# A change to a kernel

A Trainium2 kernel in raw Bass. Each change is traced through the code before it is run; then its result is given, and at the end why.

## The inputs

From the reference program:

~~~python
D_MODEL = 1024
BATCH = 1
SEQ = 256
DEPTH = 2
CHUNK = 64
Q_BLOCK = 128
EPS = 1e-6
MASK_VALUE = -1e30
TINY = 1e-30
H_A = 4
DK_A = D_MODEL // 16
DV_A = 2 * DK_A
ROT_DIM = DK_A // 4
ROPE_THETA = 500000.0
H_B = 4
DK_B = D_MODEL // 16
DV_B = D_MODEL // 16
C_WIDTH = D_MODEL // 4
CONV_WIDTH = 3
D_MIX = H_A * DV_A + H_B * DV_B + C_WIDTH
SPLIT_SIZES = (H_A * 2 * DK_A, H_A * 2 * DK_A, H_A * DV_A,
               H_B * DK_B, H_B * DK_B, H_B * DV_B, H_B * DV_B,
               C_WIDTH, C_WIDTH, C_WIDTH)
D_IN = H_A * (4 * DK_A + DV_A) + H_B * (2 * DK_B + 2 * DV_B) + 3 * C_WIDTH
N_GROUPS = 4
EXPERTS_PER_GROUP = 8
N_EXPERTS = N_GROUPS * EXPERTS_PER_GROUP
TOP_K_INNER = 2
D_EXPERT = D_MODEL // 2
MOE_BLOCK = 256
kernel_name = "hymba_style_hybrid_diffattn_hgrn2_shortconv_hmoe"
_drawn_inputs = setup_inputs
def setup_inputs(seed: int = 0) -> dict:
    key = jax.random.key(seed)
    ks = jax.random.split(key, 24)
    f32 = jnp.float32
    def nrm(k, shape, scale):
        return jax.random.normal(k, shape, f32) * scale
    def gain(k, shape):
        return 1.0 + 0.02 * jax.random.normal(k, shape, f32)
    x = jax.random.normal(ks[0], (BATCH, SEQ, D_MODEL), f32)
    offsets = jax.random.randint(ks[1], (BATCH, 1), 0, 64, dtype=jnp.int32) * CHUNK
    positions = (offsets + jnp.arange(SEQ, dtype=jnp.int32)[None, :]).astype(jnp.int32)
    return {
        "x": x,
        "positions": positions,
        "norm_mix_g": gain(ks[2], (DEPTH, D_MODEL)),
        "w_in": nrm(ks[3], (DEPTH, D_MODEL, D_IN), D_MODEL ** -0.5),
        "attn_q_norm_g": gain(ks[4], (DEPTH, DK_A)),
        "attn_k_norm_g": gain(ks[5], (DEPTH, DK_A)),
        "lambda_q1": nrm(ks[6], (DEPTH, DK_A), 0.1),
        "lambda_k1": nrm(ks[7], (DEPTH, DK_A), 0.1),
        "lambda_q2": nrm(ks[8], (DEPTH, DK_A), 0.1),
        "lambda_k2": nrm(ks[9], (DEPTH, DK_A), 0.1),
        "attn_subln_g": gain(ks[10], (DEPTH, DV_A)),
        "hgrn_lower_bounds": nrm(ks[11], (DEPTH, H_B * DK_B), 0.5),
        "hgrn_norm_g": gain(ks[12], (DEPTH, DV_B)),
        "conv_w": nrm(ks[13], (DEPTH, CONV_WIDTH, C_WIDTH), CONV_WIDTH ** -0.5),
        "w_out": nrm(ks[14], (DEPTH, D_MIX, D_MODEL), D_MIX ** -0.5),
        "norm_ffn_g": gain(ks[15], (DEPTH, D_MODEL)),
        "router_group_w": nrm(ks[16], (DEPTH, D_MODEL, N_GROUPS), D_MODEL ** -0.5),
        "router_group_b": nrm(ks[17], (DEPTH, N_GROUPS), 0.01),
        "router_expert_w": nrm(ks[18], (DEPTH, D_MODEL, N_EXPERTS), D_MODEL ** -0.5),
        "router_expert_b": nrm(ks[19], (DEPTH, N_EXPERTS), 0.01),
        "expert_w_gate": nrm(ks[20], (DEPTH, N_EXPERTS, D_MODEL, D_EXPERT), D_MODEL ** -0.5),
        "expert_w_up": nrm(ks[21], (DEPTH, N_EXPERTS, D_MODEL, D_EXPERT), D_MODEL ** -0.5),
        "expert_w_down": nrm(ks[22], (DEPTH, N_EXPERTS, D_EXPERT, D_MODEL), D_EXPERT ** -0.5),
    }
def setup_inputs(seed=0):
    import zlib
    import numpy as np
    out = dict(_drawn_inputs(seed))
    spreads = {}
    factors = {'attn_k_norm_g': 2.931,
     'hgrn_lower_bounds': 2.819,
     'hgrn_norm_g': 4.457,
     'router_group_b': 14.993,
     'router_expert_b': 10.726,
     'lambda_q2': 3.245,
     'attn_subln_g': 3.07,
     'norm_ffn_g': 3.719}
    for name, (base, spread) in spreads.items():
        noise = np.random.default_rng([zlib.crc32(name.encode()), seed]).standard_normal(out[name].shape)
        drawn = base * np.exp(spread * noise) if base else spread * noise
        out[name] = __import__('jax').numpy.asarray(drawn.astype(out[name].dtype))
    for name, factor in factors.items():
        out[name] = (out[name] * factor).astype(out[name].dtype)
    return out
~~~

## The kernel

This version passes the check below. Parts that the changes do not touch are left out, as marked.

~~~python
import math
from contextlib import ExitStack
import numpy as np
import concourse.bass as bass
from concourse import mybir
F32 = mybir.dt.float32
I32 = mybir.dt.int32
U32 = mybir.dt.uint32
ALU = mybir.AluOpType
ACT = mybir.ActivationFunctionType
AX = mybir.AxisListType.X
ds = bass.ds
# ... lines 13 to 20 stand in the diff
        self.sem, self.per, self.credit = sem, per, credit
    def after(self, turn, n):
        return turn * self.per + (n + self.credit)
class Chain:
    def __init__(self, signal, turn):
        self.own, self.turn, self.sem, self.n = signal, turn, signal.sem, 0
    def step(self):
        self.n += 1
        return self.sem
    def last(self):
        return self.own.after(self.turn, self.n)
    def end(self):
        assert self.n == self.own.per, (self.sem, self.n, self.own.per)
def hybrid_trunk(nc, a, out):
    DEPTH, D = a["norm_mix_g"].shape
    SEQ = a["x"].shape[1]
    D_IN = a["w_in"].shape[2]
    TI = SEQ // P
    KT = D // P
    DK = a["attn_q_norm_g"].shape[1]
    DV = a["attn_subln_g"].shape[1]
    HA = 4
    HC = 2 * HA
# ... lines 44 to 49 left out
    NE = a["router_expert_w"].shape[2]
# ... lines 51 to 55 left out
    CAP = 32
    UG = 4
    GROUPS = NE // UG
    MAXX = SEQ * NK // CAP
    R = 6
    AHEAD, IN_MAPS, IN_WORK, IN_HT = R, R + 1, R + 2, R + 3
    SLOT = 4096
# ... lines 63 to 65 left out
    ctx = ExitStack()
    with ctx:
        def sb(name, shape, dt=F32):
            return ctx.enter_context(nc.sbuf_tensor(name, shape, dt))
        def sig(name, per, credit=0):
            return Signal(ctx.enter_context(nc.semaphore(name)), per, credit)
# ... lines 72 to 76 left out
        ident = sb("ident", [P, P])
        before = sb("before", [P, P])
        ones = sb("ones", [P, P])
# ... lines 80 to 91 left out
        gmix = sb("gmix", [P, DEPTH, KT])
# ... lines 93 to 101 left out
        hg = work[:, 0:6, :]
# ... lines 103 to 109 left out
        G_, Q_, KEY_, D_, Z0_ = 0, 1, 2, 3, 4
# ... lines 111 to 114 left out
        bq, bf, aq, cbT, ccT, cxT = u[:, 0, :], u[:, 1, :], u[:, 2:6, :], u[:, 10, :], u[:, 11, :], u[:, 12, :]
# ... lines 116 to 120 left out
        ob = hg[:, Z0_, :]
# ... lines 122 to 131 stand in the diff
        rt, rt2, rt3 = u[:, 9, :], u[:, 10, :], u[:, 11, :]
# ... lines 133 to 153 left out
        ssq, rstd = col(0, 2), col(4, 2)
# ... lines 155 to 159 left out
        codes, gates = col(128, 4), col(132, 4)
        xcodes = col(304, 4)
# ... lines 162 to 172 left out
        expsum = col(248, 2)
# ... lines 174 to 180 stand in the diff
                    (c_cx, 256, 0)]
        WOUT = (1, 2)
        def slots_of(i):
            return (3, 4, 5) if i % 2 == 0 else (0, 1, 2)
        FIRST = [(3, 4, 5), (0, AHEAD, IN_MAPS), (1, 2, IN_WORK), (0, AHEAD, IN_MAPS)]
        def slot(s):
            if s == IN_MAPS:
                return maps[:, :, :].rearrange("p m n -> p (m n)")
            if s == IN_WORK:
                return work[:, 0:8, :].rearrange("p m n -> p (m n)")
            return ring[:, s, :]
        def down_tiles(s, half_in_ht=False):
            tiles = slot(s).rearrange("p (j n) -> p j n", j=4)
            early = hT[:, :, :].rearrange("p (j k) t -> p j (k t)", j=2)
            return [(early if half_in_ht and j < 2 else tiles)[:, j, :] for j in range(4)]
        def loads(s, i):
            if s == IN_HT:
# ... lines 198 to 215 stand in the diff
        qk_sq, qk_ok = sig("qk_sq", 2), sig("qk_ok", 2)
        qkt_ps, qkt_sb = sig("qkt_ps", 4), sig("qkt_sb", 4)
# ... lines 218 to 220 left out
        gate_sum, gate_rec, gate_ok = sig("gate_sum", 1), sig("gate_rec", 1), sig("gate_ok", 1)
# ... lines 222 to 228 stand in the diff
        top_e, exp_e, picks_ok = sig("top_e", 1), sig("exp_e", 1), sig("picks_ok", 1)
        rank_ps, routed = sig("rank_ps", 1), sig("routed", 1)
        class Experts:
            def __init__(self, t, full):
# ... lines 233 to 237 left out
                self.ye_ps, self.ye_act, self.ye_dve = sig(t + "ye_ps", 4, 2), sig(t + "ye_act", 4), sig(t + "ye_dve", 4)
# ... lines 239 to 244 stand in the diff
        OVERLAPPED = [("up", 0), ("up", 1), ("down", 0), ("up", 2), ("down", 1), ("up", 3), ("down", 2), ("down", 3)]
        GU_BANK = (4, 6)
        def settle(e):
            e.sem_inc(settled.sem, 1)
        def extra_groups(e, l):
            e.wait_ge(routed.sem, routed.after(l, 1))
            settle(e)
# ... lines 252 to 259 stand in the diff
        def by_feature(name):
            return a[name].rearrange("l (p k) -> p l k", k=KT)
        @block.sync
        def _(e):
            def mixer_section(l, n):
                c0, width, s = SECTIONS[n]
# ... lines 266 to 275 stand in the diff
            mixer_section(0, 1)
            for n, name in enumerate(("lambda_q1", "lambda_k1", "lambda_q2", "lambda_k2")):
                e.dma_start(lamv[:, n, :, :], rows(name)).then_inc(params_in.sem, 16)
# ... lines 279 to 290 left out
            for l in range(DEPTH):
                w_out = a["w_out"][l:l + 1].rearrange("l (k p) n -> p (l k) n", k=KT)
                def part(full, s, ex, n):
                    if n < 2:
                        src = a[("expert_w_gate", "expert_w_up")[n]][l:l + 1, ds(ex, 1)].rearrange("l e (p k) n -> p (l e k n)", k=KT)
                        e.dma_start(slot(s), src).then_inc(full[s].sem, 16)
                    else:
                        src = a["expert_w_down"][l:l + 1, ds(ex, 1)].rearrange("l e (p j) n -> p (l e j) n", p=P)
                        e.dma_start(slot(s).rearrange("p (j n) -> p j n", j=4), src).then_inc(full[s].sem, 16)
# ... lines 300 to 302 left out
                def unit(full, S, turn, i, ex):
                    sg, su, sd = slots_of(i)
                    e.wait_ge(S.gu_ps.sem, S.gu_ps.after(turn, i - 1))
                    part(full, sg, ex, 0)
                    part(full, su, ex, 1)
                    e.wait_ge(S.ye_ps.sem, S.ye_ps.after(turn, i - 1))
                    part(full, sd, ex, 2)
# ... lines 310 to 357 left out
                count, prior = extra_groups(e, l)
                with e.If(count > 0):
                    with e.Fori(0, count) as t:
                        e.wait_ge(main.x_added.sem, main.x_added.after(l * GROUPS + GROUPS - 1, 0))
                        for i in range(UG):
                            ex = e.value_load(xinfo[0:1, l:l + 1, ds(t * UG + (2 + i), 1)], min_val=0, max_val=NE - 1)
# ... lines 364 to 386 stand in the diff
                    y, t = (v.rearrange("p (c t) -> p c t", c=2) for v in (cxT, tap))
                    G.tensor_tensor(y[:, :, back:SEQ], y[:, :, back:SEQ], t[:, :, 0:SEQ - back], ALU.add).then_inc(c.step(), 1)
# ... lines 389 to 439 left out
        def _(e):
# ... lines 441 to 445 left out
            def transposed_rows(i, rows):
                for half in range(2):
# ... lines 448 to 454 stand in the diff
                        for i in range(TI):
                            last = T.matmul(bank[half][:, k * P:k * P + P], h[:, i, 4 * half + k, :], sel[:, i, :],
# ... lines 457 to 465 stand in the diff
                        e.wait_ge(S.full[sg].sem, loaded(sg, i))
                        e.wait_ge(S.full[su].sem, loaded(su, i))
# ... lines 468 to 481 left out
                    early = order is OVERLAPPED and i == UG - 1
                    if early:
                        e.wait_ge(S.full[IN_HT].sem, loaded(IN_HT, i))
                    down = down_tiles(sd, early)
                    for j in range(4):
                        for q in range(4):
# ... lines 488 to 504 stand in the diff
                    return ring[:, s, 0:KT * width].rearrange("p (k n) -> p k n", k=KT)
# ... lines 506 to 510 left out
                def project_columns(W, b, pair):
                    for c in range(2):
                        for k in range(KT):
                            c0 = pair * 256 + c * P
                            last = T.matmul(bank[b][:, c * SEQ:c * SEQ + SEQ], W[:, k, c0:c0 + P], hT[:, k, :],
# ... lines 516 to 522 stand in the diff
                        left, right = hg[:, KEY_, :], hg[:, Q_, :]
# ... lines 524 to 566 left out
                e.wait_ge(ht_sb.sem, ht_sb.after(l, 4))
                if l == 0:
                    e.wait_ge(rows_in.sem, 32)
# ... lines 570 to 575 stand in the diff
                project_rows(W, 7, 1)
                proj_read(2)
                level(0)
                W = section(2)
# ... lines 580 to 700 left out
                def turn_loaded(g):
                    return lambda s, i: ring_full[s].after(l, 16 * (loads(s, UG - 1) + i // 2 - 1)) + g * 32
                with e.Fori(1, GROUPS - 1) as g:
                    experts(main, l * GROUPS + g, IN_TURN, slots_of, turn_loaded(g))
                count, prior = extra_groups(e, l)
                with e.If(count > 0):
# ... lines 707 to 719 stand in the diff
                        A(sil[i % 2], bank[GU_BANK[i % 2]][:, 0:P], ACT.Exp, scale=-1.0).then_inc(S.gu_exp.sem, 1)
                        continue
                    e.wait_ge(S.ye_ps.sem, S.ye_ps.after(turn, i + 1))
                    for q in range(2):
                        last = A(ye[CAP * i:CAP * i + CAP, 2 * P * q:2 * P * q + 2 * P], bank[5][CAP * q:CAP * q + CAP, 0:2 * P], ACT.Copy)
                    last.then_inc(S.ye_act.sem, 1)
            for l in range(DEPTH):
                def row_squares(n, i):
                    if n:
                        e.wait_ge(sums_ok.sem, sums_ok.after(l, n))
                    A(x_junk, x[:, i, :], ACT.Square, accum_out=ssq[:, i:i + 1]).then_inc(sums_ok.sem, 1)
# ... lines 731 to 737 stand in the diff
# ... lines 738 to 745 left out
                    zv, dv, gv = (t.rearrange("p (b o t) -> p b o t", o=2, t=LEVELS[n]) for t in (Z, hg[:, D_, :], hg[:, G_, :]))
# ... lines 747 to 753 stand in the diff
# ... lines 754 to 771 left out
                def oa_squares(i):
# ... lines 773 to 775 left out
                    for hd in range(HA):
# ... lines 777 to 787 stand in the diff
                    A(sinb[:, :, :], ang.rearrange("p (i n) -> p i n", i=TI), ACT.Sin)
# ... lines 789 to 798 stand in the diff
                A(hg[:, G_, :], hg[:, G_, :], ACT.Ln)
                A(hg[:, Z0_, :], hg[:, Z0_, :], ACT.Ln, scale=1.0 / LN_CUT).then_inc(hg_act.sem, 1)
# ... lines 801 to 819 left out
# ... lines 820 to 826 stand in the diff
                copy_out(11)
# ... lines 828 to 864 left out
                count, prior = extra_groups(e, l)
                with e.If(count > 0):
# ... lines 867 to 873 stand in the diff
            TT, TS, STT = V.tensor_tensor, V.tensor_scalar, V.scalar_tensor_tensor
# ... lines 875 to 902 left out
            def rotations():
# ... lines 904 to 927 left out
                TS(turn_n, angc, math.pi, -2 * math.pi, ALU.is_gt, ALU.mult).then_inc(prol.step(), 1)
                e.wait_ge(prol.sem, prol.last())
# ... lines 930 to 938 stand in the diff
                    TS(gat[:, i, :], iota[:, :], codes[:, i:i + 1], gates[:, i:i + 1], ALU.is_equal, ALU.mult).then_inc(c.step(), 1)
# ... lines 940 to 945 left out
# ... lines 946 to 952 stand in the diff
                for half in range(2):
# ... lines 954 to 959 stand in the diff
                        e.wait_ge(S.gu_exp.sem, S.gu_exp.after(turn, i + 1))
                        TS(r, sil[i % 2], 1.0, None, ALU.add).then_inc(c.step(), 1)
# ... lines 962 to 971 left out
                    e.wait_ge(S.ye_ps.sem, S.ye_ps.after(turn, i + 1))
# ... lines 973 to 983 stand in the diff
                    other = list(between)
                    m = sums.shape[1]
                    v, vh, w = rs_v[:, 0:m], rs_h[:, 0:m], rs_w[:, 0:m]
                    TS(v, sums, 1.0 / n, EPS, ALU.mult, ALU.add).then_inc(c.step(), 1)
                    TS(vh, sums, -0.5 / n, -0.5 * EPS, ALU.mult, ALU.add).then_inc(c.step(), 1)
                    if other:
                        other.pop(0)()
                    e.wait_ge(c.sem, c.last())
                    TS(dst.bitcast(I32), v.bitcast(I32), -0.5, float(0x5F3759DF), ALU.mult, ALU.add).then_inc(c.step(), 1)
                    for _ in range(3):
                        if other:
                            other.pop(0)()
                        e.wait_ge(c.sem, c.last())
                        TT(w, dst, dst, ALU.mult).then_inc(c.step(), 1)
                        e.wait_ge(c.sem, c.last())
                        TT(w, w, vh, ALU.mult).then_inc(c.step(), 1)
                        e.wait_ge(c.sem, c.last())
                        STT(dst, w, 1.5, dst, ALU.add, ALU.mult).then_inc(c.step(), 1)
                    e.wait_ge(c.sem, c.last())
                def normed(i):
                    return TS(h[:, i, :, :], x[:, i, :].rearrange("p (c k) -> p k c", k=KT), rstd[:, i:i + 1], None, ALU.mult)
                def take_transposed(n, gain):
                    i, half = n % 4 // 2, n % 2
                    e.wait_ge(ht_ps.sem, ht_ps.after(l, n + 1))
# ... lines 1008 to 1022 stand in the diff
                        xs = x[:, i, half * 512:half * 512 + 512]
                        TT(xs, bank[2 * i + half][:, :], xs, ALU.add).then_inc(x_mixed.sem, 1)
                def start_of_layer():
# ... lines 1026 to 1033 left out
                    TS(subs, table[:, l, 10:11], -1.0, 1.0, ALU.mult, ALU.add).then_inc(c.step(), 1)
                    e.wait_ge(c.sem, c.last())
# ... lines 1036 to 1046 stand in the diff
                    e.wait_ge(hg_act.sem, hg_act.after(l, 2))
# ... lines 1048 to 1170 left out
                def oa_finish(i):
# ... lines 1172 to 1175 left out
                    TT(v, bank[(5, 7)[i]][:, :].rearrange("p (h d) -> p h d", d=DV),
                       rs.unsqueeze(2).to_broadcast([P, HA, DV]), ALU.mult).then_inc(c.step(), 1)
                    e.wait_ge(c.sem, c.last())
# ... lines 1179 to 1185 stand in the diff
                start_of_layer()
# ... lines 1187 to 1306 left out
                def extra_units():
# ... lines 1308 to 1334 left out
                    TT(xsum[0:1, :], xsum[0:1, :], fgrp[0:1, 0:1], ALU.add).then_inc(routed.sem, 1)
# ... lines 1336 to 1351 stand in the diff
       "expert_w_gate", "expert_w_up", "expert_w_down"]
# ... lines 1353 to 1368 left out
~~~

## The check

Each version is built for the chip and then run in the instruction-level simulator with its race detector on. The run must end, and the outputs must be finite and agree with the reference within bounds. A version can fail by a data race, a semaphore race, a deadlock, NaN or inf, wrong values, a read of memory that it has not written, or a refusal by the build. The simulator fills memory that was never written with NaN and refuses most reads of bytes that still belong to an earlier tile.

## Change 1, to the kernel above

~~~diff
--- before.py
+++ after.py
@@ -13,8 +13,9 @@
 P = 128
 CONSTS = 47
 IDENT_MADE = 13
-DVE_M = 224
+DVE_M = 225
 DVE_G = 24
+DVE_LAST = 26
 POOL_M = 2
 class Signal:
     def __init__(self, sem, per, credit=0):
@@ -122,10 +123,13 @@
         egate = hg[:, D_, :]
         xg = u[:, 2:4, :].rearrange("p a (k c) -> p (a k) c", c=P)
         ye = u[:, 4:6, :].rearrange("p a n -> p (a n)")
+        ye_last = u[:, 10, 0:2 * P]
         sel = u[:, 6, 0:TI * P].rearrange("p (i c) -> p i c", i=TI)
         gat = u[:, 6, TI * P:2 * TI * P].rearrange("p (i c) -> p i c", i=TI)
         gtmp = u[:, 7, 0:TI * P].rearrange("p (i c) -> p i c", i=TI)
         gatT = u[:, 7, TI * P:2 * TI * P]
+        spread, spreadT = gtmp, u[:, 7, 0:TI * P]
+        gat_both = u[:, 7, :]
         sil, silr, actv = ([u[:, b, n * P:n * P + P] for b in (8, 12)] for n in range(3))
         actT = [u[:, b, 3 * P:4 * P] for b in (8, 12)]
         smf = sm[:, :, :].rearrange("p m n -> p (m n)")
@@ -174,7 +178,10 @@
         warm = col(250, 1)
         rs_v, rs_h, rs_w = col(256, 16), col(272, 16), col(288, 16)
         subgl = sb("subgl", [P, DV])
-        bank = [ctx.enter_context(nc.psum_tensor(f"bank{i}", [P, 512], F32)) for i in range(8)]
+        rstd_row = sb("rstd_row", [P, SEQ])
+        diag = hg[:, Q_, 0:TI * P].rearrange("p (i t) -> p i t", i=TI)
+        psum = ctx.enter_context(nc.psum_tensor("psum", [P, 8, 512], F32))
+        bank = [psum[:, i, :] for i in range(8)]
         c_aq, c_ak, c_av, c_bq, c_bi, c_cb, c_cx = 0, 512, 1024, 1536, 2048, 2560, 3072
         assert c_cx + CW == D_IN
         SECTIONS = [(c_bq, 512, 3), (c_aq, 512, 4), (c_ak, 512, 5), (c_av, 512, 0), (c_bi, 512, 1), (c_cb, 512, 2),
@@ -198,18 +205,23 @@
                 return 1
             before = sum(s == at for _, _, at in SECTIONS) + sum(s == at for at in WOUT)
             return before + sum(s in FIRST[at] for at in range(i + 1))
-        x_in, pos_in, rows_in, out_done = sig("x_in", 0), sig("pos_in", 0), sig("rows_in", 0), sig("out_done", 0)
+        x_in = [sig(f"x_in{i}", 0) for i in range(TI)]
+        pos_in, rows_in, out_done = sig("pos_in", 0), sig("rows_in", 0), sig("out_done", 0)
         const_ok = sig("const_ok", CONSTS)
         settled = sig("settled", 0)
         dve_p = sig("dve_p", 0)
         pro_dve, pro_act, pro_pe = sig("pro_dve", 3), sig("pro_act", 0), sig("pro_pe", 0)
         gain_in, params_in, router_in = sig("gain_in", 0), sig("params_in", 0), sig("router_in", 0)
-        ring_full = [sig(f"ring_full{s}", 16 * (loads(s, UG - 1) + (2 * (GROUPS - 1) if s < R else 0)))
+        ring_full = [sig(f"ring_full{s}", 16 * (loads(s, UG - 1) + (2 * (GROUPS - 1) if s < R else 0) - (s in slots_of(UG - 1)[1:])))
                      for s in range(R + 4)]
+        up_half = [sig(f"up_half{n}", 16) for n in range(2)]
+        down_half = [sig(f"down_half{n}", 16) for n in range(2)]
+        gate_ps, tail_ps, tail_added = sig("gate_ps", 1), sig("tail_ps", TI), sig("tail_added", TI)
         xring_full = [sig(f"xring_full{i}", 32) for i in range(R)]
         dve_m = sig("dve_m", DVE_M)
-        sums_ok, h_ok, ht_ps, ht_sb = sig("sums_ok", 4), sig("h_ok", 4), sig("ht_ps", 8), sig("ht_sb", 8)
-        proj_ps, proj_sb = sig("proj_ps", 13), sig("proj_sb", 13)
+        sums_ok, h_ok, ht_ps, ht_sb = sig("sums_ok", 4), sig("h_ok", 2), sig("ht_ps", 8), sig("ht_sb", 8)
+        rstd_ok, row_ps, row_sb = sig("rstd_ok", 1), sig("row_ps", 1), sig("row_sb", 1)
+        proj_ps, cols_sb, proj_sb = sig("proj_ps", 13), sig("cols_sb", 2), sig("proj_sb", 11)
         hg_dve, hg_act, hg_qk = sig("hg_dve", 2), sig("hg_act", 3), sig("hg_qk", 1)
         z_diff, z_exp, z_ok = sig("z_diff", 8), sig("z_exp", 8), sig("z_ok", 8)
         lev_ps, lev_sb = sig("lev_ps", 9), sig("lev_sb", 9)
@@ -222,7 +234,7 @@
         gate_exp, ob_ps, ob_sq = sig("gate_exp", 1), sig("ob_ps", 1), sig("ob_sq", 1)
         ob_ok, obt_ps, obt_sb = sig("ob_ok", 1), sig("obt_ps", 1), sig("obt_sb", 1)
         pool_m = sig("pool_m", POOL_M)
-        conv_in, taps_ok = sig("conv_in", 1), sig("taps_ok", 1)
+        conv_scaled, conv_in, taps_ok = sig("conv_scaled", 3), sig("conv_in", 1), sig("taps_ok", 1)
         conv_ok, lam_sum, lam_exp = sig("conv_ok", 1), sig("lam_sum", 1), sig("lam_exp", 1)
         op_ps, x_mixed = sig("op_ps", 4), sig("x_mixed", 4)
         log_ps, top_g, exp_g = sig("log_ps", 1), sig("top_g", 1), sig("exp_g", 1)
@@ -239,6 +251,7 @@
                 self.scat_ps, self.x_added = sig(t + "scat_ps", 4), sig(t + "x_added", 4, 1)
                 self.full = full
         main = Experts("m_", ring_full)
+        last_dve = sig("last_dve", DVE_LAST)
         extra = Experts("x_", xring_full)
         block = ctx.enter_context(nc.Block())
         IN_TURN = [(part, i) for i in range(UG) for part in ("up", "down")]
@@ -252,8 +265,11 @@
             count = e.value_load(xinfo[0:1, l:l + 1, 0:1], min_val=0, max_val=MAXX // UG)
             prior = e.value_load(xinfo[0:1, l:l + 1, 1:2], min_val=0, max_val=DEPTH * MAXX // UG)
             return count, prior
-        def layer_sums(e, l):
-            e.wait_ge(main.x_added.sem, main.x_added.after(l * GROUPS + GROUPS, 0))
+        def stream_ready(e, l, i):
+            if l == 0:
+                e.wait_ge(x_in[i].sem, 16)
+            else:
+                e.wait_ge(tail_added.sem, tail_added.after(l - 1, i + 1))
         def rows(name):
             n = DEPTH * a[name].shape[1]
             return a[name].rearrange("l n -> (l n)").unsqueeze(0).to_broadcast([P, n]).rearrange("p (l n) -> p l n", l=DEPTH)
@@ -266,10 +282,12 @@
                 w_in = a["w_in"][l:l + 1].rearrange("l (p k) n -> p (l k) n", k=KT)
                 e.dma_start(ring[:, s, 0:KT * width].rearrange("p (k n) -> p k n", k=KT),
                             w_in[:, :, c0:c0 + width]).then_inc(ring_full[s].sem, 16)
+            rows_of = [a["x"][0][i * P:i * P + P] for i in range(TI)]
+            e.dma_start(x[:, 0, :], rows_of[0]).then_inc(x_in[0].sem, 16)
+            e.dma_start(x[:, 1, :], rows_of[1]).then_inc(x_in[1].sem, 16)
+            e.dma_start(gmix[:, :, :], by_feature("norm_mix_g")).then_inc(gain_in.sem, 16)
             e.dma_start(pos_i[:, :], a["positions"][0].rearrange("(i p) -> p i", p=P),
                         allow_slow_non_contiguous=True).then_inc(pos_in.sem, 16)
-            e.dma_start(gmix[:, :, :], by_feature("norm_mix_g")).then_inc(gain_in.sem, 16)
-            e.dma_start(x[:, :, :], a["x"][0].rearrange("(i p) d -> p i d", p=P)).then_inc(x_in.sem, 16)
             mixer_section(0, 0)
             e.dma_start(prow[0:DEPTH * HP, :], a["hgrn_lower_bounds"].rearrange("l (h p) -> (l h) p", p=P)).then_inc(rows_in.sem, 16)
             e.dma_start(prow[DEPTH * HP:DEPTH * 8, :], a["conv_w"].rearrange("l j (c p) -> (l j c) p", p=P)).then_inc(rows_in.sem, 16)
@@ -364,23 +382,47 @@
                             unit(xring_full, extra, prior + t, i, ex)
                         e.wait_ge(extra.x_added.sem, extra.x_added.after(prior + t, 4))
                         settle(e)
-                for i in range(UG):
-                    unit(ring_full, main, l * GROUPS + GROUPS - 1, i, (GROUPS - 1) * UG + i)
-            layer_sums(e, DEPTH - 1)
-            e.dma_start(out[0].rearrange("(i p) d -> p i d", p=P), x[:, :, :]).then_inc(out_done.sem, 16)
-            e.wait_ge(out_done.sem, 16)
+                last = l * GROUPS + GROUPS - 1
+                for i in range(UG - 1):
+                    unit(ring_full, main, last, i, (GROUPS - 1) * UG + i)
+                sg, su, sd = slots_of(UG - 1)
+                e.wait_ge(main.gu_ps.sem, main.gu_ps.after(last, UG - 2))
+                part(ring_full, sg, NE - 1, 0)
+                w_up = a["expert_w_up"][l:l + 1, NE - 1:NE].rearrange("l e (p k) n -> p (l e k n)", k=KT)
+                for half in range(2):
+                    c = slice(half * SLOT // 2, half * SLOT // 2 + SLOT // 2)
+                    e.dma_start(slot(su)[:, c], w_up[:, c]).then_inc(up_half[half].sem, 16)
+                e.wait_ge(main.ye_ps.sem, main.ye_ps.after(last, UG - 2))
+                w_down = a["expert_w_down"][l:l + 1, NE - 1:NE].rearrange("l e (p j) n -> p (l e j n)", p=P)
+                for half in range(2):
+                    c = slice(half * SLOT // 2, half * SLOT // 2 + SLOT // 2)
+                    e.dma_start(slot(sd)[:, c], w_down[:, c]).then_inc(down_half[half].sem, 16)
+            for i in range(TI):
+                stream_ready(e, DEPTH, i)
+                e.dma_start(out[0][i * P:i * P + P], x[:, i, :]).then_inc(out_done.sem, 16)
+            e.wait_ge(out_done.sem, 16 * TI)
         @block.gpsimd
         def _(e):
             def gates_and_convolution(e, l):
                 c = Chain(pool_m, l)
                 G = nc.gpsimd
                 e.wait_ge(gate_exp.sem, gate_exp.after(l, 1))
+                e.wait_ge(row_sb.sem, row_sb.after(l, 1))
                 settle(e)
                 G.tensor_scalar(egate, egate, 1.0, None, ALU.add).then_inc(gate_sum.sem, 1)
                 e.wait_ge(gate_rec.sem, gate_rec.after(l, 1))
                 gview = egate.rearrange("p (i n) -> p i n", i=TI)
                 G.tensor_tensor(gview, gview, bib[:, :, HB * DB:2 * HB * DB], ALU.mult).then_inc(gate_ok.sem, 1)
-                e.wait_ge(proj_sb.sem, proj_sb.after(l, 13))
+                by_token = rstd_row[:, :].unsqueeze(1).to_broadcast([P, 2, SEQ])
+                for n, t in enumerate((cbT, ccT)):
+                    v = t.rearrange("p (c t) -> p c t", c=2)
+                    e.wait_ge(proj_sb.sem, proj_sb.after(l, 9 + n))
+                    G.tensor_tensor(v, v, by_token, ALU.mult).then_inc(conv_scaled.sem, 1)
+                e.wait_ge(conv_scaled.sem, conv_scaled.after(l, 2))
+                v = ccT.rearrange("p (c t) -> p c t", c=2)
+                G.tensor_tensor(v, v, by_token, ALU.mult).then_inc(conv_scaled.sem, 1)
+                e.wait_ge(proj_sb.sem, proj_sb.after(l, 11))
+                e.wait_ge(conv_scaled.sem, conv_scaled.after(l, 3))
                 G.tensor_tensor(ccT, ccT, cxT, ALU.mult).then_inc(conv_in.sem, 1)
                 e.wait_ge(taps_ok.sem, taps_ok.after(l, 1))
                 for back, tap in ((1, bq), (2, bf)):
@@ -448,7 +490,7 @@
                     for k in range(4):
                         last = T.transpose(bank[2 * i + half][:, k * P:k * P + P], rows[:, 4 * half + k, :], ident[:, :])
                     last.then_inc(ht_ps.sem, 1)
-            def experts(S, turn, order, slots_of, loaded):
+            def gathered(S, turn, spread_too=False):
                 e.wait_ge(S.sel_ok.sem, S.sel_ok.after(turn, 1))
                 for half in range(2):
                     for k in range(4):
@@ -457,9 +499,68 @@
                                             start=(i == 0), stop=(i == TI - 1))
                     last.then_inc(S.gath_ps.sem, 1)
                 e.wait_ge(S.gat_ok.sem, S.gat_ok.after(turn, 1))
-                for i in range(TI):
-                    last = T.transpose(bank[2][:, i * P:i * P + P], gat[:, i, :], ident[:, :])
+                if spread_too:
+                    for i in range(TI):
+                        T.transpose(bank[2][:, i * P:i * P + P], spread[:, i, :], ident[:, :])
+                for i in range(TI):
+                    last = T.transpose(bank[2][:, (TI + i) * P:(TI + i) * P + P], gat[:, i, :], ident[:, :])
                 last.then_inc(S.gat_ps.sem, 1)
+            def last_experts(l, turn, loaded):
+                S = main
+                gathered(S, turn, True)
+                expert_units(S, turn, IN_TURN[0:2 * (UG - 1)], slots_of, loaded)
+                i = UG - 1
+                sg, su, sd = slots_of(i)
+                W = [slot(n).rearrange("p (k n) -> p k n", k=KT) for n in (sg, su)]
+                def half_up(part, ks):
+                    for k in ks:
+                        for j in range(4):
+                            last = T.matmul(bank[GU_BANK[i % 2]][CAP * j:CAP * j + CAP, part * P:part * P + P],
+                                            xg[:, k, CAP * i:CAP * i + CAP], W[part][:, k, P * j:P * j + P],
+                                            start=(k == 0), stop=(k == KT - 1))
+                    return last
+                e.wait_ge(ring_full[sg].sem, loaded(sg, i))
+                half_up(0, range(KT)).then_inc(gate_ps.sem, 1)
+                e.wait_ge(S.gat_sb.sem, S.gat_sb.after(turn, 1))
+                e.wait_ge(S.ye_act.sem, S.ye_act.after(turn, UG - 1))
+                e.wait_ge(S.ye_dve.sem, S.ye_dve.after(turn, UG - 1))
+                early = CAP * (UG - 1)
+                for n in range(4):
+                    T.matmul(bank[n][:, :], gatT[0:early, n // 2 * P:n // 2 * P + P], ye[0:early, n % 2 * 512:n % 2 * 512 + 512],
+                             start=True, stop=True).then_inc(S.scat_ps.sem, 1)
+                e.wait_ge(up_half[0].sem, up_half[0].after(l, 16))
+                half_up(1, range(0, 4))
+                e.wait_ge(up_half[1].sem, up_half[1].after(l, 16))
+                half_up(1, range(4, KT)).then_inc(S.gu_ps.sem, 1)
+                e.wait_ge(S.act_ok.sem, S.act_ok.after(turn, UG))
+                down = down_tiles(sd)
+                for j in range(4):
+                    if j % 2 == 0:
+                        e.wait_ge(down_half[j // 2].sem, down_half[j // 2].after(l, 16))
+                    for q in range(4):
+                        last = T.matmul(bank[5][CAP * q:CAP * q + CAP, 0:2 * P], actT[i % 2][:, CAP * j:CAP * j + CAP],
+                                        down[j][:, 2 * P * q:2 * P * q + 2 * P], start=(j == 0), stop=(j == 3))
+                last.then_inc(S.ye_ps.sem, 1)
+                e.wait_ge(S.x_added.sem, S.x_added.after(turn, 4))
+                e.wait_ge(S.ye_act.sem, S.ye_act.after(turn, UG))
+                e.wait_ge(S.ye_dve.sem, S.ye_dve.after(turn, UG))
+                for t in range(TI):
+                    for q in range(4):
+                        rows = slice(CAP * q, CAP * q + CAP)
+                        last = T.matmul(bank[4 * t + q][:, 0:2 * P], spreadT[rows, t * P:t * P + P], ye_last[rows, :],
+                                        start=True, stop=True)
+                    last.then_inc(tail_ps.sem, 1)
+            def experts(S, turn, order, slots_of, loaded):
+                gathered(S, turn)
+                expert_units(S, turn, order, slots_of, loaded)
+                e.wait_ge(S.gat_sb.sem, S.gat_sb.after(turn, 1))
+                e.wait_ge(S.ye_act.sem, S.ye_act.after(turn, 4))
+                e.wait_ge(S.ye_dve.sem, S.ye_dve.after(turn, 4))
+                for n in range(4):
+                    i, half = n // 2, n % 2
+                    T.matmul(bank[(6, 7, 0, 1)[n]][:, :], gatT[:, i * P:i * P + P], ye[:, half * 512:half * 512 + 512],
+                             start=True, stop=True).then_inc(S.scat_ps.sem, 1)
+            def expert_units(S, turn, order, slots_of, loaded):
                 for part, i in order:
                     sg, su, sd = slots_of(i)
                     if part == "up":
@@ -488,17 +589,10 @@
                             last = T.matmul(bank[5][CAP * q:CAP * q + CAP, 0:2 * P], actT[i % 2][:, CAP * j:CAP * j + CAP],
                                             down[j][:, 2 * P * q:2 * P * q + 2 * P], start=(j == 0), stop=(j == 3))
                     last.then_inc(S.ye_ps.sem, 1)
-                e.wait_ge(S.gat_sb.sem, S.gat_sb.after(turn, 1))
-                e.wait_ge(S.ye_act.sem, S.ye_act.after(turn, 4))
-                e.wait_ge(S.ye_dve.sem, S.ye_dve.after(turn, 4))
-                for n in range(4):
-                    i, half = n // 2, n % 2
-                    T.matmul(bank[(6, 7, 0, 1)[n]][:, :], gatT[:, i * P:i * P + P], ye[:, half * 512:half * 512 + 512],
-                             start=True, stop=True).then_inc(S.scat_ps.sem, 1)
             for l in range(DEPTH):
                 for i in range(TI):
-                    e.wait_ge(h_ok.sem, h_ok.after(l, i + 1))
-                    transposed_rows(i, h[:, i, :, :])
+                    stream_ready(e, l, i)
+                    transposed_rows(i, x[:, i, :].rearrange("p (c k) -> p k c", k=KT))
                 def section(n):
                     c0, width, s = SECTIONS[n]
                     e.wait_ge(ring_full[s].sem, ring_full[s].after(l, 32 if n == 6 else 16))
@@ -516,7 +610,10 @@
                                             start=(k == 0), stop=(k == KT - 1))
                     last.then_inc(proj_ps.sem, 1)
                 def proj_read(n):
-                    e.wait_ge(proj_sb.sem, proj_sb.after(l, n))
+                    if n <= 2:
+                        e.wait_ge(cols_sb.sem, cols_sb.after(l, n))
+                    else:
+                        e.wait_ge(proj_sb.sem, proj_sb.after(l, n - 2))
                 def level(n):
                     if n == 0:
                         e.wait_ge(hg_qk.sem, hg_qk.after(l, 1))
@@ -570,6 +667,10 @@
                     T.transpose(bank[0][:, 0:DEPTH * 8], prow[:, :], ident[0:DEPTH * 8, 0:DEPTH * 8]).then_inc(pro_pe.sem, 1)
                 W = section(0)
                 project_columns(W, 4, 0)
+                e.wait_ge(rstd_ok.sem, rstd_ok.after(l, 1))
+                for i in range(TI):
+                    last = T.matmul(bank[3][:, i * P:i * P + P], ones[:, :], diag[:, i, :], start=True, stop=True)
+                last.then_inc(row_ps.sem, 1)
                 project_columns(W, 5, 1)
                 W = section(1)
                 project_rows(W, 6, 0)
@@ -707,13 +808,24 @@
                     with e.Fori(0, count) as t:
                         e.wait_ge(main.x_added.sem, main.x_added.after(l * GROUPS + GROUPS - 1, 0))
                         experts(extra, prior + t, IN_TURN, slots_of, lambda s, i: xring_full[s].after(prior + t, 16 * (i // 2 + 1)))
-                experts(main, l * GROUPS + GROUPS - 1, IN_TURN, slots_of, turn_loaded(GROUPS - 1))
+                last_experts(l, l * GROUPS + GROUPS - 1, turn_loaded(GROUPS - 1))
         @block.scalar
         def _(e):
             A = nc.scalar.activation
             def experts(S, turn, order):
                 e.wait_ge(S.gat_ps.sem, S.gat_ps.after(turn, 1))
-                A(gatT, bank[2][:, 0:TI * P], ACT.Copy).then_inc(S.gat_sb.sem, 1)
+                A(gatT, bank[2][:, TI * P:2 * TI * P], ACT.Copy).then_inc(S.gat_sb.sem, 1)
+                expert_units(S, turn, order)
+            def last_experts(l, turn):
+                S, i = main, UG - 1
+                e.wait_ge(S.gat_ps.sem, S.gat_ps.after(turn, 1))
+                A(gat_both, bank[2][:, :], ACT.Copy).then_inc(S.gat_sb.sem, 1)
+                expert_units(S, turn, IN_TURN[0:2 * (UG - 1)])
+                e.wait_ge(gate_ps.sem, gate_ps.after(l, 1))
+                A(sil[i % 2], bank[GU_BANK[i % 2]][:, 0:P], ACT.Exp, scale=-1.0).then_inc(S.gu_exp.sem, 1)
+                e.wait_ge(S.ye_ps.sem, S.ye_ps.after(turn, UG))
+                A(ye_last[:, 0:P], bank[5][:, 0:P], ACT.Copy).then_inc(S.ye_act.sem, 1)
+            def expert_units(S, turn, order):
                 for part, i in order:
                     if part == "up":
                         e.wait_ge(S.gu_ps.sem, S.gu_ps.after(turn, i + 1))
@@ -731,7 +843,10 @@
                 def copy_out(n):
                     b = (4, 5, 6, 7, 0, 1, 2, 3, 0, 1, 0, 1, 6)[n - 1]
                     e.wait_ge(proj_ps.sem, proj_ps.after(l, n))
-                    A(u[:, n - 1, :], bank[b][:, :], ACT.Copy).then_inc(proj_sb.sem, 1)
+                    if n <= 10:
+                        A(u[:, n - 1, :], bank[b][:, :], ACT.Copy, scale=rstd[:, (n - 1) % TI:(n - 1) % TI + 1]).then_inc(proj_sb.sem, 1)
+                    else:
+                        A(u[:, n - 1, :], bank[b][:, :], ACT.Copy).then_inc(proj_sb.sem, 1)
                 def decays(n):
                     if n >= 3:
                         e.wait_ge(lev_ps.sem, lev_ps.after(l, n - 1))
@@ -747,7 +862,7 @@
                     A(zv[:, :, 0, :], dv[:, :, 0, :], ACT.Exp, scale=-1.0)
                     A(zv[:, :, 1, :], (gv if LEVELS[n] == CHUNK else dv)[:, :, 1, :], ACT.Exp).then_inc(z_exp.sem, 1)
                 def qk_squares(i):
-                    e.wait_ge(proj_sb.sem, proj_sb.after(l, 5 + i))
+                    e.wait_ge(proj_sb.sem, proj_sb.after(l, 3 + i))
                     if i:
                         e.wait_ge(qk_ok.sem, qk_ok.after(l, 1))
                     A(smf[:, 0:2 * 512].rearrange("p (j n) -> p j n", j=2), qk[:, :, i, :], ACT.Square).then_inc(qk_sq.sem, 1)
@@ -777,11 +892,8 @@
                         last = A(oa_junk[:, hd, :], bank[(5, 7)[i]][:, hd * DV:hd * DV + DV], ACT.Square,
                                  accum_out=oa_ms[:, 4 * i + hd:4 * i + hd + 1])
                     last.then_inc(oa_sq.sem, 1)
-                if l:
-                    layer_sums(e, l - 1)
-                else:
-                    e.wait_ge(x_in.sem, 16)
-                for i in range(TI):
+                for i in range(TI):
+                    stream_ready(e, l, i)
                     row_squares(i, i)
                 if l == 0:
                     e.wait_ge(pro_dve.sem, 1)
@@ -789,10 +901,10 @@
                     A(cosb[:, :, :], angc.rearrange("p (i n) -> p i n", i=TI), ACT.Sin).then_inc(pro_act.sem, 1)
                     e.wait_ge(pro_dve.sem, 3)
                     A(lbt, lbt, ACT.Exp).then_inc(pro_act.sem, 1)
-                copy_out(1)
-                e.wait_ge(proj_sb.sem, proj_sb.after(l, 1))
+                e.wait_ge(row_ps.sem, row_ps.after(l, 1))
+                A(rstd_row[:, :], bank[3][:, 0:SEQ], ACT.Copy).then_inc(row_sb.sem, 1)
+                e.wait_ge(cols_sb.sem, cols_sb.after(l, 1))
                 A(hg[:, Z0_, :], bq, ACT.Exp, scale=-1.0).then_inc(hg_act.sem, 1)
-                copy_out(2)
                 e.wait_ge(hg_dve.sem, hg_dve.after(l, 1))
                 A(hg[:, Z0_ + 1, :], hg[:, D_, :], ACT.Exp, scale=-1.0).then_inc(hg_act.sem, 1)
                 e.wait_ge(hg_dve.sem, hg_dve.after(l, 2))
@@ -820,7 +932,7 @@
                 qkt_out(1)
                 copy_out(10)
                 decays(8)
-                e.wait_ge(proj_sb.sem, proj_sb.after(l, 10))
+                e.wait_ge(proj_sb.sem, proj_sb.after(l, 8))
                 e.wait_ge(z_exp.sem, z_exp.after(l, 8))
                 A(egate.rearrange("p (i n) -> p i n", i=TI), bib[:, :, HB * DB:2 * HB * DB], ACT.Exp, scale=-1.0).then_inc(gate_exp.sem, 1)
                 softmax_exp(0)
@@ -867,7 +979,7 @@
                     with e.Fori(0, count) as t:
                         e.wait_ge(main.x_added.sem, main.x_added.after(l * GROUPS + GROUPS - 1, 0))
                         experts(extra, prior + t, IN_TURN)
-                experts(main, l * GROUPS + GROUPS - 1, IN_TURN)
+                last_experts(l, l * GROUPS + GROUPS - 1)
         @block.vector
         def _(e):
             V = nc.vector
@@ -930,9 +1042,47 @@
                 TT(angc, angc, turn_n, ALU.add).then_inc(prol.step(), 1)
                 e.wait_ge(prol.sem, prol.last())
                 TS(angc, angc, PI, -PI, ALU.min, ALU.max).then_inc(prologue.step(), 1)
-            def experts(S, turn, order, codes, meanwhile=None):
-                c = Chain(S.dve, turn)
-                e.wait_ge(c.sem, c.last())
+            def experts(S, turn, order, codes, l, chain_turn, meanwhile=None):
+                c = Chain(S.dve, chain_turn)
+                e.wait_ge(c.sem, c.last())
+                gathered(S, turn, codes, l, c, meanwhile)
+                expert_units(S, turn, order, c)
+                for n in range(4):
+                    e.wait_ge(S.scat_ps.sem, S.scat_ps.after(turn, n + 1))
+                    xs = x[:, n // 2, n % 2 * 512:n % 2 * 512 + 512]
+                    TT(xs, bank[(6, 7, 0, 1)[n]][:, :], xs, ALU.add).then_inc(S.x_added.sem, 1)
+                c.end()
+            def last_experts(l, turn):
+                S, i, c = main, UG - 1, Chain(last_dve, l)
+                e.wait_ge(main.dve.sem, main.dve.after(l * (GROUPS - 1) + GROUPS - 2, DVE_G))
+                gathered(S, turn, codes, l, c, None, True)
+                expert_units(S, turn, IN_TURN[0:2 * (UG - 1)], c)
+                gu, r = bank[GU_BANK[i % 2]], silr[i % 2]
+                e.wait_ge(S.gu_exp.sem, S.gu_exp.after(turn, UG))
+                TS(r, sil[i % 2], 1.0, None, ALU.add).then_inc(c.step(), 1)
+                e.wait_ge(c.sem, c.last())
+                V.reciprocal(r, r).then_inc(c.step(), 1)
+                e.wait_ge(c.sem, c.last())
+                TT(r, gu[:, 0:P], r, ALU.mult).then_inc(c.step(), 1)
+                for n in range(4):
+                    e.wait_ge(S.scat_ps.sem, S.scat_ps.after(turn, n + 1))
+                    xs = x[:, n // 2, n % 2 * 512:n % 2 * 512 + 512]
+                    TT(xs, bank[n][:, :], xs, ALU.add).then_inc(S.x_added.sem, 1)
+                e.wait_ge(S.gu_ps.sem, S.gu_ps.after(turn, UG))
+                e.wait_ge(c.sem, c.last())
+                TT(actv[i % 2], gu[:, P:2 * P], r, ALU.mult).then_inc(c.step(), 1)
+                e.wait_ge(c.sem, c.last())
+                V.transpose(actT[i % 2].rearrange("p (j c) -> p j c", j=4),
+                            actv[i % 2].rearrange("p (r j) -> p j r", j=4)).then_inc(S.act_ok.sem, 1)
+                e.wait_ge(S.ye_ps.sem, S.ye_ps.after(turn, UG))
+                V.tensor_copy(ye_last[:, P:2 * P], bank[5][:, P:2 * P]).then_inc(S.ye_dve.sem, 1)
+                e.wait_ge(S.x_added.sem, S.x_added.after(turn, 4))
+                for t in range(TI):
+                    e.wait_ge(tail_ps.sem, tail_ps.after(l, t + 1))
+                    xs = x[:, t, :].rearrange("p (q n) -> p q n", q=4)
+                    TT(xs, psum[:, 4 * t:4 * t + 4, 0:2 * P], xs, ALU.add).then_inc(tail_added.sem, 1)
+                c.end()
+            def gathered(S, turn, codes, l, c, meanwhile=None, spread_too=False):
                 for i in range(TI):
                     TS(sel[:, i, :], iota[:, :], codes[:, i:i + 1], None, ALU.is_equal).then_inc(c.step(), 1)
                 for i in range(TI):
@@ -946,7 +1096,15 @@
                 for i in range(TI):
                     TS(gtmp[:, i, :], iota[:, :], codes[:, TI + i:TI + i + 1], gates[:, TI + i:TI + i + 1], ALU.is_equal, ALU.mult).then_inc(c.step(), 1)
                 e.wait_ge(c.sem, c.last())
-                TT(gat, gat, gtmp, ALU.add).then_inc(S.gat_ok.sem, 1)
+                if spread_too:
+                    TT(gat, gat, gtmp, ALU.add).then_inc(c.step(), 1)
+                    e.wait_ge(c.sem, c.last())
+                    for i in range(TI):
+                        last = V.tensor_copy(spread[:, i, :].rearrange("p (q s) -> p q s", q=4),
+                                             gat[:, i, CAP * (UG - 1):CAP * UG].unsqueeze(1).to_broadcast([P, 4, CAP]))
+                        last.then_inc(S.gat_ok.sem if i else c.step(), 1)
+                else:
+                    TT(gat, gat, gtmp, ALU.add).then_inc(S.gat_ok.sem, 1)
                 TS(codes, codes, -float(UG * CAP), None, ALU.add).then_inc(c.step(), 1)
                 if meanwhile:
                     meanwhile()
@@ -954,6 +1112,7 @@
                     e.wait_ge(S.gath_ps.sem, S.gath_ps.after(turn, half + 1))
                     TT(xg[:, 4 * half:4 * half + 4, :], bank[half][:, :].rearrange("p (k c) -> p k c", k=4),
                        gffn[:, l, 4 * half:4 * half + 4].unsqueeze(2).to_broadcast([P, 4, P]), ALU.mult).then_inc(S.xg_ok.sem, 1)
+            def expert_units(S, turn, order, c):
                 for part, i in order:
                     if part == "up":
                         gu, r = bank[GU_BANK[i % 2]], silr[i % 2]
@@ -973,11 +1132,6 @@
                     for q in range(2, 4):
                         last = V.tensor_copy(ye[CAP * i:CAP * i + CAP, 2 * P * q:2 * P * q + 2 * P], bank[5][CAP * q:CAP * q + CAP, 0:2 * P])
                     last.then_inc(S.ye_dve.sem, 1)
-                for n in range(4):
-                    e.wait_ge(S.scat_ps.sem, S.scat_ps.after(turn, n + 1))
-                    xs = x[:, n // 2, n % 2 * 512:n % 2 * 512 + 512]
-                    TT(xs, bank[(6, 7, 0, 1)[n]][:, :], xs, ALU.add).then_inc(S.x_added.sem, 1)
-                c.end()
             for l in range(DEPTH):
                 c = Chain(dve_m, l)
                 def rsqrt(dst, sums, n, between=()):
@@ -1008,15 +1162,20 @@
                     TT(hT[:, 4 * half:4 * half + 4, i * P:i * P + P], bank[n % 4][:, :].rearrange("p (k c) -> p k c", k=4),
                        gain[:, l, 4 * half:4 * half + 4].unsqueeze(2).to_broadcast([P, 4, P]), ALU.mult).then_inc(ht_sb.sem, 1)
                 def mixer_norm():
-                    e.wait_ge(sums_ok.sem, sums_ok.after(l, 2))
-                    rsqrt(rstd, ssq, D)
-                    for i in range(TI):
-                        normed(i).then_inc(h_ok.sem, 1)
                     if l == 0:
                         e.wait_ge(gain_in.sem, 16)
                     for n in range(4):
                         take_transposed(n, gmix)
+                    e.wait_ge(sums_ok.sem, sums_ok.after(l, 2))
+                    rsqrt(rstd, ssq, D)
+                    for i in range(TI):
+                        last = TS(diag[:, i, :], ident[:, :], rstd[:, i:i + 1], None, ALU.mult)
+                        last.then_inc(rstd_ok.sem if i else c.step(), 1)
                     V.memset(sT, 0.0).then_inc(c.step(), 1)
+                def take_columns(n, dst):
+                    e.wait_ge(proj_ps.sem, proj_ps.after(l, n))
+                    TT(dst.rearrange("p (c t) -> p c t", c=2), bank[3 + n][:, :].rearrange("p (c t) -> p c t", c=2),
+                       rstd_row[:, :].unsqueeze(1).to_broadcast([P, 2, SEQ]), ALU.mult).then_inc(cols_sb.sem, 1)
                 def residual(i):
                     for half in range(2):
                         e.wait_ge(op_ps.sem, op_ps.after(l, 2 * i + half + 1))
@@ -1036,11 +1195,14 @@
                     TS(subgl[:, :], subg[:, l, :], subs, None, ALU.mult).then_inc(c.step(), 1)
                 def hgrn_inputs():
                     G, Q, K, Dt, A0, A1 = (hg[:, n, :] for n in range(6))
+                    e.wait_ge(row_sb.sem, row_sb.after(l, 1))
+                    take_columns(1, bq)
                     e.wait_ge(hg_act.sem, hg_act.after(l, 1))
                     TS(A0, A0, 1.0, None, ALU.add).then_inc(c.step(), 1)
                     e.wait_ge(c.sem, c.last())
                     V.reciprocal(A0, A0).then_inc(c.step(), 1)
-                    e.wait_ge(proj_sb.sem, proj_sb.after(l, 2))
+                    take_columns(2, bf)
+                    e.wait_ge(cols_sb.sem, cols_sb.after(l, 2))
                     TS(Dt, bf, -80.0, None, ALU.max).then_inc(hg_dve.sem, 1)
                     e.wait_ge(c.sem, c.last())
                     TT(Q, bq, A0, ALU.mult).then_inc(c.step(), 1)
@@ -1179,7 +1341,6 @@
                     TT(v, v, subgl[:, :].unsqueeze(1).to_broadcast([P, HA, DV]), ALU.mult).then_inc(oa_ok.sem, 1)
                 if l == 0:
                     rotations()
-                    e.wait_ge(x_in.sem, 16)
                 mixer_norm()
                 if l == 0:
                     lower_bounds()
@@ -1336,16 +1497,16 @@
                     e.wait_ge(c.sem, c.last())
                     TT(xcodes, base4, full4, ALU.add).then_inc(c.step(), 1)
                 e.wait_ge(c.sem, c.last())
-                experts(main, l * GROUPS, OVERLAPPED, codes, extra_units)
+                experts(main, l * GROUPS, OVERLAPPED, codes, l, l * (GROUPS - 1), extra_units)
                 c.end()
                 e.wait_ge(c.sem, c.last())
                 with e.Fori(1, GROUPS - 1) as g:
-                    experts(main, l * GROUPS + g, IN_TURN, codes)
+                    experts(main, l * GROUPS + g, IN_TURN, codes, l, l * (GROUPS - 1) + g)
                 count, prior = extra_groups(e, l)
                 with e.If(count > 0):
                     with e.Fori(0, count) as t:
-                        experts(extra, prior + t, IN_TURN, xcodes)
-                experts(main, l * GROUPS + GROUPS - 1, IN_TURN, codes)
+                        experts(extra, prior + t, IN_TURN, xcodes, l, prior + t)
+                last_experts(l, l * GROUPS + GROUPS - 1)
 INS = ["x", "positions", "norm_mix_g", "w_in", "attn_q_norm_g", "attn_k_norm_g", "lambda_q1", "lambda_k1",
        "lambda_q2", "lambda_k2", "attn_subln_g", "hgrn_lower_bounds", "hgrn_norm_g", "conv_w", "w_out",
        "norm_ffn_g", "router_group_w", "router_group_b", "router_expert_w", "router_expert_b",
~~~

### Trace

1. Hunks in order.
 - Constants: `DVE_M` 225, `DVE_LAST` 26.
 - Aliases: `ye_last` (u row 10), `spread`/`spreadT`/`gat_both` (u row 7), `rstd_row`, `diag` (hg row Q_), one `psum` tensor with `bank[i]` views.
 - Semaphores: `x_in` per tile; new `up_half`, `down_half`, `gate_ps`, `tail_ps`, `tail_added`, `rstd_ok`, `row_ps`, `row_sb`, `cols_sb`, `conv_scaled`, `last_dve`; `h_ok` 4 to 2, `proj_sb` 13 to 11, `ring_full` reduced for slots 1 and 2.
 - SP: x loads split, half loads for the last expert, output split.
 - Pool: convolution inputs scaled by `rstd_row`.
 - PE: raw x transposed, row matmul into bank 3, `last_experts` (early scatter to banks 0-3, tail to banks 0-7).
 - ACT: scaled `copy_out`, `rstd_row` copy, `last_experts`.
 - DVE: the mixer norm comes after the transposes; `take_columns`, `last_experts`.

2. Chain counts. `dve_m` gains one step: the first `diag` write uses `c.step()` and the second goes to `rstd_ok`. 224+1=225. `DVE_G`=24 is four units of four steps (TS, reciprocal, and two TT) plus 8 in the gather. The last turn has 8, plus the `gat` add and the first `spread` copy (10), plus 3×4=12, plus TS, reciprocal, TT, TT=4. The total is 26, which equals `DVE_LAST`. `main.dve` now runs 7 turns per layer. `main.dve.after(l * (GROUPS - 1) + GROUPS - 2, DVE_G)` is the end of turn 7l+6, which the loop reaches.

3. Projection counts. `copy_out` now serves n=3..13, 11 increments. cbT is n=11 so count 9, ccT is 10, cxT is 11; Pool waits on `9 + n` and then 11. The egate input is n=9 and n=10, the last at count 8, matching `proj_sb.after(l, 8)`. `qk_squares(i)` moved from 5+i to 3+i. These close.

4. Does the scaling give the right numbers? hT is now gain times raw x. The row matmul of ones with diag gives rstd of token t in every partition. n=3..10 scale by `rstd[:, (n - 1) % TI]`, so n=3 is tile 0 and n=4 tile 1. cxT stays unscaled while ccT is multiplied twice, so ccT·cxT carries rstd squared, as needed; `conv_scaled` 2 separates the two multiplies and 3 precedes the product. cbT is scaled once. The values close.

5. Bank 3 in the mixer. PE writes it after `ht_sb` 4 and `rstd_ok`. ACT reads it and raises `row_sb`. The later projection n=8 into bank 3 comes after `proj_read(2)`, hence `cols_sb` 2, which DVE raises only after `row_sb`. `diag` in row Q_ is overwritten only after that same `row_sb`. Whether the prologue's angle buffers share row Q_ stands in omitted lines.

6. Does the removed `e.wait_ge(x_in.sem, 16)` on DVE expose x? DVE first touches x in `residual`, behind `op_ps`; PE passed both `stream_ready` waits before it. Ordered. For layer 1, PE writes banks 0 and 1 after `tail_added` 1, which covers DVE's read of banks 0-3; banks 2 and 3 come after `tail_added` 2.

7. `h_ok` per 2. The two mixer increments are gone. Any FFN waits on `h_ok` would be in omitted lines, so a wait numbered 3 or 4 there cannot be confirmed or excluded.

8. Ring counts. Slots of expert 3 are (0, 1, 2). Slot 0 still uses `ring_full`; slots 1 and 2 lose one load of 16 each, the exact `- (s in slots_of(UG - 1)[1:])`. SP waits for `gu_ps` 2 before writing slot 1 and for `ye_ps` 2 before writing slot 2, the counts that `unit` used for i=3. Halves are 2048 columns: k 0..3 of 512, and j 0..1 of 1024. PE waits for `up_half[0]` before k=0 and for `down_half[j // 2]` at j=0 and 2. Closed.

9. Spread path. `spread[token, 32q+s] = gat[token, 96+s]`. Transposed, row 32q+s holds expert 3's gate. `ye_last` row 32q+s holds output columns 256q..256q+255 from bank 5. The tail matmul for q contracts 32 rows into bank 4t+q, and DVE adds `psum[:, 4t:4t+4, 0:256]` to x viewed as four chunks. The row tiles differ between q, but so do the banks. The early scatter covers rows 0..95 only. Values close.

10. Last expert, up path. `half_up(0, range(KT))` fills bank 6 columns 0:128 and raises `gate_ps`. ACT then runs `A(sil[i % 2], bank[GU_BANK[i % 2]][:, 0:P], ACT.Exp...)`, a bank 6 read on all four quadrants. DVE then runs `TT(r, gu[:, 0:P], r, ALU.mult)`, also bank 6. PE meanwhile waits for `gat_sb`, `ye_act` 3, `ye_dve` 3, issues four scatters, waits for `up_half[0]` and runs `half_up(1, ...)` into bank 6 columns 128:256.
 Does any of these waits follow the two reads? `ye_act` 3 comes from expert 2, before the Exp on ACT. `ye_dve` 3 also precedes DVE's TT. `up_half` comes from DMA. The next signal from ACT or DVE that PE waits for, `act_ok` 4, is waited on after the writes. The bytes are disjoint and start=True clears only bits, so the gate data survives. The bank and quadrants are the same, though, and the Trainium skill's PSUM page says a TensorE write together with a ScalarE or VectorE read in one bank and quadrant is a collision whatever the columns. Nothing orders them.

11. Last expert, down path. Both `A(ye_last[:, 0:P], bank[5][:, 0:P], ACT.Copy)` and `V.tensor_copy(ye_last[:, P:2 * P], bank[5][:, P:2 * P])` wait only on `ye_ps` 4 and are released by one increment. Both read bank 5 on partitions 0..127. The regular path gives ACT quadrants 0 and 1 and DVE quadrants 2 and 3 (`CAP*q` rows), which is disjoint. The new split is by columns, so all four quadrants are shared. The PSUM page counts read against read as a collision too. DVE's preceding wait is already met in the usual order, so the two start nearly together.

12. Other hazards of the tail. PE waits for `x_added` 4 (banks 0-3 drained), `ye_act` 4 and `ye_dve` 4 (bank 5), and it passed `act_ok` 4 (bank 6) and 3 (bank 4). `gat_both` overwrites `spread` only after `gat_ps`. sil[1] is rewritten after `gate_ps`, which follows PE's `act_ok` 3. No wait cycle: DVE's `scat_ps` waits precede its `gu_ps` 4 wait, and PE issues in that same order.

13. Weighing. The values, counts and slots that can be followed close. Two PSUM bank sharings do not: bank 6 between PE's up half and the ACT/DVE gate reads, met first in layer 0's last group, and bank 5 between the ACT and DVE copies soon after. Both have disjoint bytes, so a purely byte-wise detector would let them by; that and any omitted `h_ok` waits are the doubt. The forecast is an unordered access reported as a PSUM bank conflict.

Verdict before the run: it fails with a data race (chance of passing: 45 in 100).

### Result

The version failed with a data race.

~~~text
PsumBankConflict: PSUM bank conflict (core 0): PE WRITE(psum) and the earlier Activation READ(psum) both use PSUM bank 6, partitions 0-31, and nothing orders them: the earlier instruction is Activation instruction #197 and engine PE is only synchronized with Activation instructions through #196.
Prior Instruction I-4141 : ACT Activation wait:S[gate_ps]>=1 out=[dt.float32@work_set+9216:[[9728, 128], [1, 128]]] in=[dt.float32@psum_set+3072:[[4096, 128], [1, 128]], 0, -1, 0] func=ActivationFunctionType.Exp  update:S[m_gu_exp]++1
Current Instruction I-2235 :  PE Matmult wait:S[up_half0]>=16 out=[dt.float32@psum_set+3200:[[4096, 32], [1, 128]]] in=[dt.float32@ring_set+4096:[[28672, 128], [1, 128]], dt.float32@work_set+4192:[[9728, 128], [1, 32]]] start_tensor_calc=True stop_tensor_calc=False tile_size=(128, 32) tile_position=(0, 0) 
~~~

## Trying a fix

Step 10 found this. The printed conflict is its gate Exp, Activation #197, against the first `half_up(1, ...)` matmul after `up_half0`, on bank 6, partitions 0-31. Moving the up product to bank 4 preserves the overlap. Step 11's bank 5 sharing gets a split by quadrant.

~~~diff
--- before.py
+++ after.py
@@ -516,5 +516,5 @@
                     for k in ks:
                         for j in range(4):
-                            last = T.matmul(bank[GU_BANK[i % 2]][CAP * j:CAP * j + CAP, part * P:part * P + P],
+                            last = T.matmul(bank[GU_BANK[(i + part) % 2]][CAP * j:CAP * j + CAP, part * P:part * P + P],
                                             xg[:, k, CAP * i:CAP * i + CAP], W[part][:, k, P * j:P * j + P],
                                             start=(k == 0), stop=(k == KT - 1))
@@ -825,5 +825,5 @@
                 A(sil[i % 2], bank[GU_BANK[i % 2]][:, 0:P], ACT.Exp, scale=-1.0).then_inc(S.gu_exp.sem, 1)
                 e.wait_ge(S.ye_ps.sem, S.ye_ps.after(turn, UG))
-                A(ye_last[:, 0:P], bank[5][:, 0:P], ACT.Copy).then_inc(S.ye_act.sem, 1)
+                A(ye_last[0:2 * CAP, :], bank[5][0:2 * CAP, 0:2 * P], ACT.Copy).then_inc(S.ye_act.sem, 1)
             def expert_units(S, turn, order):
                 for part, i in order:
@@ -1071,10 +1071,10 @@
                 e.wait_ge(S.gu_ps.sem, S.gu_ps.after(turn, UG))
                 e.wait_ge(c.sem, c.last())
-                TT(actv[i % 2], gu[:, P:2 * P], r, ALU.mult).then_inc(c.step(), 1)
+                TT(actv[i % 2], bank[GU_BANK[(i + 1) % 2]][:, P:2 * P], r, ALU.mult).then_inc(c.step(), 1)
                 e.wait_ge(c.sem, c.last())
                 V.transpose(actT[i % 2].rearrange("p (j c) -> p j c", j=4),
                             actv[i % 2].rearrange("p (r j) -> p j r", j=4)).then_inc(S.act_ok.sem, 1)
                 e.wait_ge(S.ye_ps.sem, S.ye_ps.after(turn, UG))
-                V.tensor_copy(ye_last[:, P:2 * P], bank[5][:, P:2 * P]).then_inc(S.ye_dve.sem, 1)
+                V.tensor_copy(ye_last[2 * CAP:4 * CAP, :], bank[5][2 * CAP:4 * CAP, 0:2 * P]).then_inc(S.ye_dve.sem, 1)
                 e.wait_ge(S.x_added.sem, S.x_added.after(turn, 4))
                 for t in range(TI):
~~~

Before the up matmuls PE has waited for `ye_act` 3 and `ye_dve` 3, which follow all of unit 2's reads of bank 4, so bank 4 is free. `act_ok` 4 covers its new reader before the tail reuses it. In bank 5, ACT takes partitions 0-63 and DVE 64-127, together the same 256 columns. No wait or count changes. The remaining risk is layer 1 and omitted lines, which this run never reached. Chance of passing: 79 in 100.

The patched version passed the check.

The pass confirms that banks 4 and 6 for up and gate satisfy the check; the patched version was not run on a chip. It cures the bank 6 sharing, adds no wait and gives up no overlap. By the printed lines bank 7, unused in the last group until the tail, could also hold the up product. The bank 5 split was not tested alone. "omitted lines, which this run never reached" is too wide: layer 0's omitted mixer lines had already run.

## Why change 1 failed

The rule, from the Trainium skill's PSUM page: accesses by two engines to one bank and 32-partition quadrant must be ordered, whatever the columns, reads against reads included. Before the change, `gu_ps` came after both products, and the bank 5 copies took different `CAP*q` rows.

A run on a chip could go wrong: the page measured such overlaps as `PSUM_COLLISION`, with colliding readers mostly getting wrong data. Whether these accesses overlap in time on a chip was not measured.

The trace in hindsight. The forecast was right. Step 10 decided it: it names bank 6, both accesses and the missing wait. The result settles the doubt in step 13: between two engines in PSUM the checker goes by bank and partitions, not by bytes. The bank 5 sharing of step 11 is never named by a message; the patched version removes it, so no run shows whether the check would have refused it. The `h_ok` question of step 7 and the row Q_ question of step 5 rest on left-out lines; the patch leaves both untouched, and neither fails the simulator. The gather's 8 steps in step 2 also lean on left-out lines.

To carry over. When one matmul phase is split so that readers start on the first half, check that the second half's writes go to another PSUM bank or quadrant, or wait for those readers; disjoint columns do not help.
